# A change to a kernel

A Trainium2 kernel in Tile. Each change is traced through the code before it is run; then its result is given, and at the end why.

## The inputs

From the reference program:

~~~python
D_MODEL = 1024
BATCH = 1
SEQ = 1024
DEPTH = 1
N_META = 16
ATT_HEAD_DIM = 64
ATT_HEADS = D_MODEL // 128
ATT_WIDTH = ATT_HEADS * ATT_HEAD_DIM
Q_BLOCK = 128
SSM_WIDTH = D_MODEL // 2
SSM_GROUP_CH = 16
SSM_GROUPS = SSM_WIDTH // SSM_GROUP_CH
SSM_STATE = 64
DT_MIN = 0.001
DT_MAX = 0.1
IN_COLS = 3 * ATT_WIDTH + SSM_WIDTH + 2 * D_MODEL
MOE_GROUPS = 4
EXPERTS_PER_GROUP = 8
N_EXPERTS = MOE_GROUPS * EXPERTS_PER_GROUP
INNER_TOP_K = 2
EXPERT_FF = D_MODEL // 2
MOE_BLOCK = 128
RMS_EPS = 1e-6
NEG_BIG = -1e30
kernel_name = "hybrid_stickbreak_s5_hmoe_block"
_drawn_inputs = setup_inputs
def setup_inputs(seed: int = 0) -> dict:
    key = jax.random.key(seed)
    ks = jax.random.split(key, 32)
    nrm = jax.random.normal
    f32 = jnp.float32
    D, G, P, C, S = D_MODEL, SSM_GROUPS, SSM_STATE, SSM_GROUP_CH, SSM_WIDTH
    lam_im0 = math.pi * jnp.arange(P, dtype=f32)
    return {
        "x": nrm(ks[0], (BATCH, SEQ, D), f32),
        "meta_tokens": nrm(ks[1], (N_META, D), f32),
        "norm_mix_g": 1.0 + 0.01 * nrm(ks[2], (DEPTH, D), f32),
        "w_in": nrm(ks[3], (DEPTH, D, IN_COLS), f32) * D ** -0.5,
        "ssm_lambda_re": -0.5 + 0.01 * nrm(ks[4], (DEPTH, G, P), f32),
        "ssm_lambda_im": lam_im0 + 0.01 * nrm(ks[5], (DEPTH, G, P), f32),
        "ssm_log_dt": jax.random.uniform(ks[6], (DEPTH, G), f32, math.log(DT_MIN), math.log(DT_MAX)),
        "ssm_b_re": nrm(ks[7], (DEPTH, G, P, C), f32) * (2 * C) ** -0.5,
        "ssm_b_im": nrm(ks[8], (DEPTH, G, P, C), f32) * (2 * C) ** -0.5,
        "ssm_c_re": nrm(ks[9], (DEPTH, G, C, P), f32) * P ** -0.5,
        "ssm_c_im": nrm(ks[10], (DEPTH, G, C, P), f32) * P ** -0.5,
        "ssm_d": nrm(ks[11], (DEPTH, S), f32),
        "ssm_glu_w": nrm(ks[12], (DEPTH, S, S), f32) * S ** -0.5,
        "ssm_glu_b": 0.01 * nrm(ks[13], (DEPTH, S), f32),
        "w_branch_attn": nrm(ks[14], (DEPTH, ATT_WIDTH, D), f32) * ATT_WIDTH ** -0.5,
        "w_branch_ssm": nrm(ks[15], (DEPTH, S, D), f32) * S ** -0.5,
        "w_out": nrm(ks[16], (DEPTH, D, D), f32) * D ** -0.5,
        "norm_ffn_g": 1.0 + 0.01 * nrm(ks[17], (DEPTH, D), f32),
        "router_group_w": nrm(ks[18], (DEPTH, D, MOE_GROUPS), f32) * D ** -0.5,
        "router_group_b": 0.01 * nrm(ks[19], (DEPTH, MOE_GROUPS), f32),
        "router_expert_w": nrm(ks[20], (DEPTH, D, N_EXPERTS), f32) * D ** -0.5,
        "router_expert_b": 0.01 * nrm(ks[21], (DEPTH, N_EXPERTS), f32),
        "expert_w1": nrm(ks[22], (DEPTH, N_EXPERTS, D, EXPERT_FF), f32) * D ** -0.5,
        "expert_w3": nrm(ks[23], (DEPTH, N_EXPERTS, D, EXPERT_FF), f32) * D ** -0.5,
        "expert_w2": nrm(ks[24], (DEPTH, N_EXPERTS, EXPERT_FF, D), f32) * EXPERT_FF ** -0.5,
        "norm_final_g": 1.0 + 0.01 * nrm(ks[25], (D,), f32),
    }
def setup_inputs(seed=0):
    import zlib
    import numpy as np
    out = dict(_drawn_inputs(seed))
    spreads = {}
    factors = {'meta_tokens': 4.266,
     'norm_mix_g': 3.888,
     'ssm_lambda_re': 8.0,
     'ssm_glu_b': 7.956,
     'norm_ffn_g': 2.861,
     'router_group_b': 3.491,
     'router_expert_b': 4.307,
     'norm_final_g': 5.606}
    for name, (base, spread) in spreads.items():
        noise = np.random.default_rng([zlib.crc32(name.encode()), seed]).standard_normal(out[name].shape)
        drawn = base * np.exp(spread * noise) if base else spread * noise
        out[name] = jnp.asarray(drawn.astype(out[name].dtype))
    for name, factor in factors.items():
        out[name] = (out[name] * factor).astype(out[name].dtype)
    return out
~~~

## The kernel

This version passes the check below. Parts that the changes do not touch are left out, as marked.

~~~python
import math
from contextlib import ExitStack
import numpy as np
import concourse.bass as bass
import concourse.tile as tile
from concourse import mybir
from concourse._compat import with_exitstack
from concourse.masks import make_identity
F32 = mybir.dt.float32
F32R = mybir.dt.float32r
BF = mybir.dt.bfloat16
I32 = mybir.dt.int32
AF = mybir.ActivationFunctionType
OP = mybir.AluOpType
PSUM = bass.MemoryType.PSUM
DRAM = bass.MemoryType.DRAM
D = 1024
S = 1024
NM = 16
L = S + NM
NT = S // 128
KD = D // 128
HD = 64
G = 32
CH = 16
T = 8
NCH = L // T
NE = 32
FF = 512
EPS = 1e-6
BIG = 1.0e30
RN = 12582912.0
OOB = 1 << 24
SSM_STEPS = 26
CH3 = ((0, 352), (352, 696), (696, 1040))
CH2 = ((NM, NM + 512), (NM + 512, L))
def _f(ap):
    return ap.bitcast(F32)
def weave(main, fill, n_main, n_fill):
    done = 0
    for k in range(n_main):
        next(main, None)
        while done * n_main < (k + 1) * n_fill:
            next(fill, None)
            done += 1
def drain(*gens):
    for g in gens:
        for _ in g:
            pass
@with_exitstack
def tile_block(ctx, tc, i, out):
    nc = tc.nc
    V, A, P = nc.vector, nc.scalar, nc.gpsimd
    def pool(c, name, bufs=1, side=None, **kw):
        return c.enter_context(tc.tile_pool(name=name, bufs=bufs, side=side, reuse_waits="tile", **kw))
    def bcast(src, n):
        return bass.AP(tensor=src.tensor, offset=src.offset, ap=[[0, 128], [1, n]])
    con = pool(ctx, "con")
    dr = pool(ctx, "dr", space=DRAM)
    ident = con.tile([128, 128], F32, name="ident")
    make_identity(nc, ident)
    u_d = dr.tile([512, T, NCH], F32, name="u_d")
    y_d = dr.tile([512, T, 128], F32, name="y_d")
    attn_d = dr.tile([512, S], F32, name="attn_d")
    gate_d = dr.tile([2 * D, S], F32, name="gate_d")
    h2_d = dr.tile([S, D], F32, name="h2_d")
    hn_d = dr.tile([S, D], F32, name="hn_d")
    tab_d = dr.tile([1024, NE * 4], I32, name="tab_d")
    ye_d = dr.tile([2 * S, D], F32, name="ye_d")
    def split(h, l, src, heng=None, leng=None):
        (A if heng is None else heng).copy(h, src)
        (V if leng is None else leng).tensor_sub(l, src, _f(h))
    def rstd(p, r, ss, n):
        a = p.tile([128, 1], F32, name="rs_a")
        b = p.tile([128, 1], F32, name="rs_b")
        t = p.tile([128, 1], I32, name="rs_t")
        V.tensor_scalar(a[:n], ss[:n], 1.0 / D, EPS, op0=OP.mult, op1=OP.add)
        V.tensor_scalar(t[:n], a[:n].bitcast(I32), 1, None, op0=OP.logical_shift_right)
        V.tensor_scalar(r[:n].bitcast(I32), t[:n], -1.0, 1597463007.0, op0=OP.mult, op1=OP.add)
        for _ in range(4):
            V.scalar_tensor_tensor(b[:n], r[:n], a[:n], r[:n], op0=OP.mult, op1=OP.mult)
            V.tensor_scalar(b[:n], b[:n], -0.5, 1.5, op0=OP.mult, op1=OP.add)
            V.tensor_mul(r[:n], r[:n], b[:n])
    def norm(p, dst, x, g, n=128):
        ss = p.tile([128, 1], F32, name="ss")
        r = p.tile([128, 1], F32, name="rs_r")
        A.activation(dst[:n], x[:n], AF.Square, accum_out=ss[:n])
        rstd(p, r, ss, n)
        V.scalar_tensor_tensor(dst[:n], x[:n], r[:n], g[:n], op0=OP.mult, op1=OP.mult)
    def mm3(ps, wh, wl, xh, xl, first, last):
        nc.tensor.matmul(ps, lhsT=wh, rhs=xh, start=first, stop=False)
        nc.tensor.matmul(ps, lhsT=wh, rhs=xl, start=False, stop=False)
        nc.tensor.matmul(ps, lhsT=wl, rhs=xh, start=False, stop=last)
    with ExitStack() as ca:
        ps = pool(ca, "ps", space=PSUM)
        cw = ExitStack()
        wp = pool(cw, "wp", side="right")
        def load_w(srcs):
            r = wp.tile([128, 8, 128], F32, name="wr", bufs=3)
            k0 = 0
            for s in srcs:
                n = s.shape[1]
                nc.sync.dma_start(r[:, k0:k0 + n, :], s)
                k0 += n
            h = wp.tile([128, 8, 128], F32R, name="wh", bufs=2)
            l = wp.tile([128, 8, 128], F32R, name="wl", bufs=2)
            split(h[:, :k0], l[:, :k0], r[:, :k0])
            return h, l
        win = i["w_in"].rearrange("(k p) c -> p k c", p=128)
        gb = con.tile([128, 4], F32, name="glb")
        nc.scalar.dma_start(gb, i["glu_b"])
        ei = con.tile([128, 128], I32, name="ei")
# ... lines 113 to 115 left out
        with ExitStack() as cx:
            xp = pool(cx, "xp")
            xh = xp.tile([128, KD, L], F32R, name="xh")
            xl = xp.tile([128, KD, L], F32R, name="xl")
            gp = pool(cx, "gp", bufs=2)
            def proj(col, chunks, evac):
                h, l = load_w([win[:, :, col:col + 128]])
                for n0, n1 in chunks:
                    t = ps.tile([128, 512], F32, name="mm", bufs=3)
                    for k in range(KD):
                        mm3(t[:, :n1 - n0], h[:, k, :], l[:, k, :], xh[:, k, n0:n1], xl[:, k, n0:n1], k == 0, k == KD - 1)
                    evac(t, n0, n1)
                    yield
            def gates(ms):
                for m in ms:
                    gt = gp.tile([128, S], F32, name="gt")
                    def ev_g(t, n0, n1):
                        A.activation(gt[:, n0 - NM:n1 - NM], t[:, :n1 - n0], AF.Sigmoid)
                    yield from proj(2048 + m * 128, CH2, ev_g)
                    nc.sync.dma_start(gate_d[m * 128:m * 128 + 128, :], gt)
            with ExitStack() as c1:
                p = pool(c1, "n1", bufs=2)
                g = p.tile([128, D], F32, name="g", bufs=1)
                nc.scalar.dma_start(g, bcast(i["norm_mix_g"], D))
                def norms():
                    for t in range(NT + 1):
                        n, c0 = (128, NM + (t - 1) * 128) if t else (NM, 0)
                        x = p.tile([128, D], F32, name="x", bufs=3)
                        nc.sync.dma_start(x[:n], i["x"][(t - 1) * 128:t * 128, :] if t else i["meta"])
                        xn = p.tile([128, D], F32, name="xn")
                        norm(p, xn, x, g, n)
                        for hf in range(2):
                            tp = ps.tile([128, 4, 128], F32, name="tr", bufs=2)
                            for q in range(4):
                                k = hf * 4 + q
                                nc.tensor.transpose(tp[:, q, :n], xn[:n, k * 128:k * 128 + 128], ident[:n, :n])
                            ks = slice(hf * 4, hf * 4 + 4)
                            split(xh[:, ks, c0:c0 + n], xl[:, ks, c0:c0 + n], tp[:, :, :n])
                        yield
                def ssm_in():
                    for b in range(4):
                        ut = p.tile([128, T, NCH], F32, name="ut")
                        def ev_u(t, n0, n1):
                            A.copy(ut[:, :, n0 // T:n1 // T], t[:, :n1 - n0].rearrange("p (c t) -> p t c", t=T))
                        yield from proj(1536 + b * 128, CH3, ev_u)
                        nc.sync.dma_start(u_d[b * 128:b * 128 + 128], ut)
                drain(norms())
                drain(ssm_in())
            gen = gates(range(16))
            with ExitStack() as c2:
                weave(ssm(tc, pool(c2, "ssm"), ps, i, ident, u_d, y_d, bcast), gen, SSM_STEPS, 20)
            with ExitStack() as c3:
                ap = pool(c3, "att", bufs=2)
                st = {}
                drain(att_proj(tc, ap, ps, proj, ident, 0, st))
                for hp in range(4):
                    fill = att_proj(tc, ap, ps, proj, ident, hp + 1, st) if hp < 3 else gen
                    weave(att_pair(tc, ap, ps, ident, hp, st, attn_d), fill, 8, 8)
                    if hp < 3:
                        drain(fill)
            drain(gen)
        with ExitStack() as c4:
            mp = pool(c4, "mp")
            mh = mp.tile([128, KD, S], F32R, name="mh")
            ml = mp.tile([128, KD, S], F32R, name="ml")
            with ExitStack() as c5:
                sp = pool(c5, "sp", side="right")
                sh = sp.tile([128, 4, S], F32R, name="sh")
                sl = sp.tile([128, 4, S], F32R, name="sl")
                with ExitStack() as c6:
                    p = pool(c6, "glu", bufs=2)
                    yh = p.tile([128, 4, S], F32R, name="yh", bufs=1)
                    yl = p.tile([128, 4, S], F32R, name="yl", bufs=1)
                    yd = y_d.rearrange("f t c -> f (t c)")
                    for k in range(4):
                        y = p.tile([128, S], F32, name="y", bufs=3)
                        nc.sync.dma_start(y, yd[k * 128:k * 128 + 128, :])
                        split(yh[:, k], yl[:, k], y)
                    wg = i["glu_w"].rearrange("(k p) c -> p k c", p=128)
                    for m in range(4):
                        y = p.tile([128, S], F32, name="y", bufs=3)
                        nc.sync.dma_start(y, yd[m * 128:m * 128 + 128, :])
                        h, l = load_w([wg[:, :, m * 128:m * 128 + 128]])
                        st = p.tile([128, S], F32, name="st", bufs=1)
                        for q in range(2):
                            t = ps.tile([128, 512], F32, name="mm", bufs=3)
                            c = slice(q * 512, q * 512 + 512)
                            for k in range(4):
                                mm3(t, h[:, k, :], l[:, k, :], yh[:, k, c], yl[:, k, c], k == 0, k == 3)
                            sg = p.tile([128, 512], F32, name="sg")
                            A.activation(sg, t, AF.Sigmoid, bias=gb[:, m:m + 1])
                            V.tensor_mul(st.rearrange("p (c t) -> p t c", t=T)[:, q * 4:q * 4 + 4, :],
                                         sg.rearrange("p (t c) -> p t c", t=4),
                                         y[:, c].rearrange("p (t c) -> p t c", t=4))
                        split(sh[:, m], sl[:, m], st)
                p = pool(c5, "br", bufs=2)
                ah = p.tile([128, 4, S], F32R, name="ah", bufs=1)
                al = p.tile([128, 4, S], F32R, name="al", bufs=1)
                for k in range(4):
                    a = p.tile([128, S], F32, name="a", bufs=2)
                    nc.sync.dma_start(a, attn_d[k * 128:k * 128 + 128, :])
                    split(ah[:, k], al[:, k], a)
                wa = i["w_branch_attn"].rearrange("(k p) c -> p k c", p=128)
                wb = i["w_branch_ssm"].rearrange("(k p) c -> p k c", p=128)
                for m in range(KD):
                    h, l = load_w([wa[:, :, m * 128:m * 128 + 128], wb[:, :, m * 128:m * 128 + 128]])
                    ga = p.tile([128, S], F32, name="ga")
                    gb = p.tile([128, S], F32, name="gb")
                    nc.sync.dma_start(ga, gate_d[m * 128:m * 128 + 128, :])
                    nc.sync.dma_start(gb, gate_d[D + m * 128:D + m * 128 + 128, :])
                    for q in range(2):
                        c = slice(q * 512, q * 512 + 512)
                        t = ps.tile([128, 512], F32, name="mm", bufs=3)
                        for k in range(4):
                            mm3(t, h[:, k, :], l[:, k, :], ah[:, k, c], al[:, k, c], k == 0, k == 3)
                        t2 = ps.tile([128, 512], F32, name="qk", bufs=2)
                        for k in range(4):
                            mm3(t2, h[:, 4 + k, :], l[:, 4 + k, :], sh[:, k, c], sl[:, k, c], k == 0, k == 3)
                        V.tensor_mul(ga[:, c], ga[:, c], t)
                        V.tensor_mul(gb[:, c], gb[:, c], t2)
                        P.tensor_add(ga[:, c], ga[:, c], gb[:, c])
                        split(mh[:, m, c], ml[:, m, c], ga[:, c])
            cw.close()
            rp = pool(ctx, "raw", side="right")
            def raw(src, shape):
                r = rp.tile(shape, F32, name="r", bufs=6)
                nc.sync.dma_start(r, src)
                return r
            rt = out_proj(tc, c4, pool, ps, i, ident, mh, ml, h2_d, hn_d, tab_d, norm, split, bcast, con, raw)
    moe(tc, ctx, pool, i, ident, rt, hn_d, ye_d, tab_d, h2_d, norm, split, bcast, con, out, raw)
def ssm(tc, p, ps, i, ident, u_d, y_d, bcast):
    nc = tc.nc
    V, A, P = nc.vector, nc.scalar, nc.gpsimd
    def W(name, shape=(128, G), dt=F32, bufs=1):
        return p.tile(list(shape), dt, name=name, bufs=bufs)
    lr, li, ld = W("lr"), W("li"), W("ld")
    nc.scalar.dma_start(lr, i["lam_re"])
    nc.scalar.dma_start(li, i["lam_im"])
    nc.scalar.dma_start(ld, bcast(i["log_dt"], G))
    sg, nsg = W("sgn", (128, 1)), W("nsgn", (128, 1))
    V.memset(sg[0:64], 1.0)
    V.memset(sg[64:128], -1.0)
    V.tensor_scalar(nsg, sg, -1.0, None, op0=OP.mult)
    def rnd(o, x, scale):
        V.tensor_scalar(o, x, scale, RN, op0=OP.mult, op1=OP.add)
        V.tensor_scalar(o, o, -RN, None, op0=OP.add)
    def exp(o, x):
        k, q, a, c, e = W("ek"), W("eq"), W("ea"), W("ec"), W("ee", dt=I32)
        V.tensor_scalar(c, x, -87.0, 88.0, op0=OP.max, op1=OP.min)
        rnd(k, c, 1.0 / math.log(2))
        V.scalar_tensor_tensor(q, k, -0.693359375, c, op0=OP.mult, op1=OP.add)
        V.scalar_tensor_tensor(q, k, 2.12194440054690583e-4, q, op0=OP.mult, op1=OP.add)
        V.tensor_scalar(a, q, 1 / 5040.0, None, op0=OP.mult)
        for f in (1 / 720.0, 1 / 120.0, 1 / 24.0, 1 / 6.0, 0.5, 1.0):
            V.scalar_tensor_tensor(a, a, f, q, op0=OP.add, op1=OP.mult)
        V.tensor_scalar(a, a, 1.0, None, op0=OP.add)
        V.tensor_scalar(k, k, 127.0, 8388608.0, op0=OP.add, op1=OP.mult)
        V.tensor_copy(e, k)
        V.tensor_mul(o, a, _f(e))
    dt, th, z, mag = W("dt"), W("th"), W("z"), W("mag")
    exp(dt, ld)
    V.tensor_mul(th, li, dt)
    V.tensor_mul(z, lr, dt)
    exp(mag, z)
    k, q, s, c, q2, m = W("k"), W("q"), W("s"), W("c"), W("q2"), W("m_")
# ... lines 281 to 292 left out
    V.scalar_tensor_tensor(s, s, 1.0, q, op0=OP.add, op1=OP.mult)
# ... lines 294 to 296 left out
    V.tensor_scalar(c, c, 1.0, None, op0=OP.add)
# ... lines 298 to 303 left out
    Lr, Li = W("Lr", (128, T + 1, G)), W("Li", (128, T + 1, G))
    V.memset(Lr[:, 0], 1.0)
    V.memset(Li[:, 0], 0.0)
    V.tensor_mul(Lr[:, 1], mag, c)
    V.tensor_mul(Li[:, 1], mag, s)
    t1, t2 = W("t1", (128, 4, G)), W("t2", (128, 4, G))
    n = 1
    while n < T:
        a, b = t1[:, :n], t2[:, :n]
        ar, ai = Lr[:, 1:n + 1], Li[:, 1:n + 1]
        br, bi = (x[:, n:n + 1].to_broadcast([128, n, G]) for x in (Lr, Li))
        V.tensor_mul(a, ai, bi)
        V.tensor_mul(b, ar, br)
# ... lines 317 to 320 left out
        n *= 2
    d8 = W("d8")
    V.tensor_mul(d8, mag, mag)
    V.tensor_mul(d8, d8, d8)
    V.tensor_mul(d8, d8, d8)
    wr, wi, wt = W("wr"), W("wi"), W("wt")
    for _ in range(3):
        V.tensor_mul(wt, s, s)
        V.tensor_mul(wr, c, c)
        V.tensor_mul(wi, c, s)
        V.tensor_sub(c, wr, wt)
        V.tensor_scalar(s, wi, 2.0, None, op0=OP.mult)
    den, nr, fr, fi = W("den"), W("nr"), W("fr"), W("fi")
# ... lines 334 to 336 left out
    V.tensor_add(den, den, nr)
    V.tensor_scalar(nr, Lr[:, 1], -1.0, None, op0=OP.add)
    V.tensor_mul(fr, nr, lr)
    V.tensor_mul(a, Li[:, 1], li)
    V.tensor_add(fr, fr, a)
    V.tensor_mul(fi, Li[:, 1], lr)
    V.tensor_mul(a, nr, li)
    V.tensor_sub(fi, fi, a)
# ... lines 345 to 351 left out
    X, X2, C1, C2, BA, BB, u1 = (W(n, (128, G, CH)) for n in ("X", "X2", "C1", "C2", "BA", "BB", "u1"))
    for x, x2, src in ((X, X2, i["b"]), (C1, C2, i["c"])):
        nc.scalar.dma_start(x, src)
        nc.scalar.dma_start(x2[0:64], src[64:128])
        nc.scalar.dma_start(x2[64:128], src[0:64])
    dd = W("dd", (CH, G))
    nc.scalar.dma_start(dd, i["d_skip"])
    def b16(t):
        return t[:, :, None].to_broadcast([128, G, CH])
    V.tensor_scalar(X2, X2, nsg, None, op0=OP.mult)
    V.tensor_mul(BA, X, b16(fr))
    P.tensor_mul(u1, X2, b16(fi))
    V.tensor_add(BA, BA, u1)
    V.tensor_mul(BB, X2, b16(fr))
    P.tensor_mul(u1, X, b16(fi))
    V.tensor_sub(BB, BB, u1)
    V.tensor_scalar(C1, C1, sg, None, op0=OP.mult)
    V.tensor_scalar(C2, C2, -1.0, None, op0=OP.mult)
    N = NCH - 1
    for blk in range(4):
        gs = slice(8 * blk, 8 * blk + 8)
        def bj(t, n):
            return t[:, gs, None, :].to_broadcast([128, 8, n, CH])
        def lj(t, n, rev=False):
            v = t[:, 0:n, gs]
            if rev:
                v = v[:, ::-1, :]
            return v.rearrange("p j g -> p g j")[:, :, :, None].to_broadcast([128, 8, n, CH])
        yield
        RC, RS = W("RC", (128, 8, N)), W("RS", (128, 8, N))
        V.memset(RC[:, :, 0:1], 1.0)
# ... lines 383 to 407 left out
        E = W("E", (128, 8, 128))
        for g0 in (0, 4):
            tp = ps.tile([128, 4, 128], F32, name="tr", bufs=2)
# ... lines 411 to 413 left out
        KP = W("KP", (CH, 8, 2, 128))
        P.memset(KP[:, :, 0], 0.0)
        for g0 in (0, 4):
            tp = ps.tile([128, 4, 128], F32, name="tr", bufs=2)
# ... lines 418 to 424 left out
        M = W("M", (128, 8, 128))
# ... lines 426 to 429 left out
        U = W("U", (128, 8, NCH), bufs=2)
# ... lines 431 to 435 left out
        for g0, g1 in ((0, 3), (3, 6), (6, 8)):
            bp = ps.tile([128, 3, N], F32, name="qk", bufs=2)
# ... lines 438 to 443 left out
        V.scalar_tensor_tensor(R, m, sg, R, op0=OP.mult, op1=OP.add)
# ... lines 445 to 451 left out
        V.scalar_tensor_tensor(R, m, nsg, R, op0=OP.mult, op1=OP.add)
        yield
        Y = W("Y", (128, 8, 128), bufs=1)
        for h in range(2):
            yp = ps.tile([128, 4, 128], F32, name="mm", bufs=3)
# ... lines 457 to 464 left out
            V.tensor_mul(qq, qq, yp)
            A.activation(qq, qq, AF.Sigmoid, scale=2 * math.sqrt(2 / math.pi))
            V.tensor_mul(Y[:, h * 4:h * 4 + 4], qq, yp)
        for ti in range(T):
            nc.sync.dma_start(bass.AP(tensor=y_d.tensor, offset=y_d.offset + blk * 128 * S + ti * 128,
                                        ap=[[S, CH], [CH * S, 8], [1, 128]]), Y[ti * CH:ti * CH + CH])
def att_proj(tc, p, ps, proj, ident, hp, st):
    nc = tc.nc
    V, A, P = nc.vector, nc.scalar, nc.gpsimd
    if True:
        qs = [p.tile([128, S], F32R, name="qs", bufs=3) for _ in range(2)]
        k1 = [p.tile([128, L], F32R, name="kh", bufs=3) for _ in range(2)]
        k2 = [p.tile([128, L], F32R, name="kl", bufs=3) for _ in range(2)]
        vf = p.tile([128, L], F32, name="vf", bufs=1)
        def ev_q(t, n0, n1):
            n, m = n1 - n0, n0 - NM
            for e in range(2):
                a, b = slice(64 * e, 64 * e + 64), slice(64 - 64 * e, 128 - 64 * e)
                A.copy(qs[e][a, m:m + n], t[a, :n])
                V.tensor_sub(qs[e][b, m:m + n], t[a, :n], _f(qs[e][a, m:m + n]))
        def ev_k(t, n0, n1):
            n = n1 - n0
            for e in range(2):
                a, b = slice(64 * e, 64 * e + 64), slice(64 - 64 * e, 128 - 64 * e)
                A.copy(k1[e][a, n0:n1], t[a, :n])
                A.copy(k1[e][b, n0:n1], t[a, :n])
                V.tensor_sub(k2[e][a, n0:n1], t[a, :n], _f(k1[e][a, n0:n1]))
                V.tensor_sub(k2[e][b, n0:n1], t[a, :n], _f(k1[e][a, n0:n1]))
        def ev_v(t, n0, n1):
            A.copy(vf[:, n0:n1], t[:, :n1 - n0])
        yield from proj(hp * 128, CH2, ev_q)
        yield from proj(512 + hp * 128, CH3, ev_k)
        yield from proj(1024 + hp * 128, CH3, ev_v)
        Vt = p.tile([128, 9, 2, 2, HD], F32R, name="V", bufs=2)
        for t0 in (0, 4, 8):
            ts = range(t0, min(9, t0 + 4))
            tp = ps.tile([128, 4, 2, HD], F32, name="tr", bufs=2)
            n = 128 if t0 < 8 else NM
            for kt in ts:
                c0 = NM + kt * 128 if kt < 8 else 0
                nc.tensor.transpose(tp[:n, kt - t0].rearrange("p a b -> p (a b)"), vf[:, c0:c0 + n], ident)
            m = len(ts)
            A.copy(Vt[:n, t0:t0 + m, :, 0, :], tp[:n, :m])
            V.tensor_sub(Vt[:n, t0:t0 + m, :, 1, :], tp[:n, :m], _f(Vt[:n, t0:t0 + m, :, 0, :]))
        st[hp] = qs, k1, k2, Vt
def att_pair(tc, p, ps, ident, hp, st, attn_d):
    nc = tc.nc
    V, A, P = nc.vector, nc.scalar, nc.gpsimd
    qs, k1, k2, Vt = st[hp]
    if True:
        for e in range(2):
            ao = p.tile([64, S], F32, name="ao", bufs=1)
            for j in range(4):
                wts = []
                for qi in (2 * j, 2 * j + 1):
                    W = NM + 128 * (qi + 1)
                    be = p.tile([128, L], F32, name="be", bufs=3)
                    pr = p.tile([128, L], F32, name="pr", bufs=2)
                    nch = (W + 511) // 512
                    step = -(-W // nch // 8) * 8
                    for c0 in range(0, W, step):
                        c1 = min(W, c0 + step)
                        z = ps.tile([128, 512], F32, name="qk", bufs=2)
                        q = qs[e][:, qi * 128:qi * 128 + 128]
# ... lines 529 to 538 left out
                po = ps.tile([128, 256], F32, name="pv", bufs=1)
                q1 = 2 * j + 1
                items = [(8, 2)] + [(kt, 2) for kt in range(q1)] + [(q1, 1)]
                for b0 in range(0, len(items), 2):
                    blk = items[b0:b0 + 2]
                    tp = ps.tile([128, 2, 2, 128], F32, name="tr", bufs=2)
                    wh = p.tile([128, 2, 2, 128], F32R, name="wth", bufs=3)
                    wl = p.tile([128, 2, 2, 128], F32R, name="wtl", bufs=3)
# ... lines 547 to 556 left out
                    for n, s, q in reg:
                        A.copy(wh[:n, s, q], tp[:n, s, q])
                        V.tensor_sub(wl[:n, s, q], tp[:n, s, q], _f(wh[:n, s, q]))
                    for s, (kt, nq) in enumerate(blk):
                        n = 128 if kt < 8 else NM
                        for r, t in enumerate((wh, wl)):
                            nc.tensor.matmul(po[:, (2 - nq) * 128:256], lhsT=Vt[:n, kt, e].rearrange("p a b -> p (a b)"),
                                             rhs=t[:n, s, 2 - nq:2].rearrange("p a b -> p (a b)"),
                                             start=(b0 + s == 0 and r == 0), stop=(b0 + s == len(items) - 1 and r == 1),
                                             skip_group_check=True)
                A.copy(ao[:, j * 256:j * 256 + 256], po[64:128, :])
                V.tensor_add(ao[:, j * 256:j * 256 + 256], po[0:64, :], ao[:, j * 256:j * 256 + 256])
                if j == 3:
                    nc.sync.dma_start(attn_d[(2 * hp + e) * 64:(2 * hp + e) * 64 + 64, :], ao)
                yield
def out_proj(tc, c4, pool, ps, i, ident, mh, ml, h2_d, hn_d, tab_d, norm, split, bcast, con, raw):
    nc = tc.nc
    V, A, P = nc.vector, nc.scalar, nc.gpsimd
    p = pool(c4, "op", bufs=2)
    wo = i["w_out"].rearrange("(k p) c -> p k c", p=128)
    W = []
    for ku in range(4):
        r = raw(wo[:, ku * 2:ku * 2 + 2, :], [128, 2, D])
        h = p.tile([128, 2, D], F32R, name="woh", bufs=4)
        l = p.tile([128, 2, D], F32R, name="wol", bufs=4)
        split(h, l, r)
        W.append((h, l))
    tri = con.tile([128, 128], BF, name="tri")
    ones = con.tile([128, 128], BF, name="ones")
    V.memset(ones, 1.0)
    P.affine_select(out=tri, in_=ones, pattern=[[1, 128]], base=0, channel_multiplier=-1, compare_op=OP.is_gt, fill=0.0)
    ie = con.tile([128, NE], F32, name="ie")
    P.iota(ie, pattern=[[1, NE]], base=-64, channel_multiplier=0, allow_small_or_imprecise_dtypes=True)
    eg = con.tile([128, 4, 8], F32, name="eg")
    P.iota(eg, pattern=[[1, 4], [0, 8]], base=-64, channel_multiplier=0, allow_small_or_imprecise_dtypes=True)
    rb = con.tile([128, 36], F32, name="rb")
    nc.scalar.dma_start(rb, bcast(i["router_b"], 36))
    rw = con.tile([128, KD, 36], F32, name="rw")
    nc.scalar.dma_start(rw, i["router_w"].rearrange("(k p) c -> p k c", p=128))
    g2 = p.tile([128, D], F32, name="g2", bufs=1)
    nc.scalar.dma_start(g2, bcast(i["norm_ffn_g"], D))
    OH = con.tile([128, NT, NE], BF, name="OH")
    tok = con.tile([128, NT, 2], I32, name="tok")
    P.iota(tok, pattern=[[128, NT], [S, 2]], base=0, channel_multiplier=1)
    for t in range(NT):
            ts = slice(t * 128, t * 128 + 128)
            h2 = p.tile([128, D], F32, name="h2")
            nc.sync.dma_start(h2, i["x"][ts, :])
            os = [ps.tile([128, 512], F32, name="mm", bufs=3) for _ in range(2)]
# ... lines 606 to 615 left out
            hn = p.tile([128, D], F32, name="hn")
            norm(p, hn, h2, g2)
            nc.sync.dma_start(hn_d[ts, :], hn)
            hT = p.tile([128, KD, 128], F32, name="hT", bufs=1)
            for q in range(2):
                tp = ps.tile([128, 4, 128], F32, name="tr", bufs=2)
# ... lines 622 to 624 left out
            lp = ps.tile([128, 512], F32, name="qk", bufs=2)
# ... lines 626 to 628 left out
    lp = ps.tile([128, 512], F32, name="qk", bufs=2)
    for t in range(NT):
        nc.tensor.matmul(lp[:, :NE], lhsT=ones, rhs=OH[:, t], start=(t == 0), stop=(t == NT - 1))
    ov = con.tile([128, NE], F32, name="ov")
    cum = con.tile([128, NE], F32, name="cum")
    one = con.tile([128, NE], F32, name="one")
    nov = con.tile([128, 1], I32, name="nov")
    V.memset(one, 1.0)
    V.tensor_scalar(ov, lp[:, :NE], 1.0 / 128, -1.0 / 128 - 127.0 / 256, op0=OP.mult, op1=OP.add)
    V.tensor_scalar(ov, ov, RN, None, op0=OP.add)
    V.tensor_scalar(ov, ov, -RN, 0.0, op0=OP.add, op1=OP.max)
    V.tensor_tensor_scan(cum, one, ov, 0.0, op0=OP.mult, op1=OP.add)
    V.tensor_copy(nov, cum[:, NE - 1:NE])
    tab = con.tile([128, NE, 4], I32, name="tab")
    nc.sync.dma_start(tab, tab_d[0:128].rearrange("p (e w) -> p e w", w=4))
    return dict(tab=tab, ov=ov, cum=cum, nov=nov)
def route(nc, p, ps, t, lp, rb, ie, eg, tri, ones, OH, tok, tab_d):
    V, A, P = nc.vector, nc.scalar, nc.gpsimd
    def w(name, n, dt=F32):
        return p.tile([128, n], dt, name=name)
    lg = w("lg", 36)
    V.tensor_add(lg, lp[:, :36], rb)
    gl, el = lg[:, 0:4], lg[:, 4:36]
# ... lines 652 to 654 left out
    def first_max(vals, ids, n, mcol, c):
        V.tensor_reduce(mcol, vals, axis=mybir.AxisListType.X, op=OP.max)
        V.tensor_scalar(cd[:, :n], vals, mcol, -64.0, op0=OP.is_equal, op1=OP.mult)
        V.tensor_add(cd[:, :n], cd[:, :n], ids)
        V.tensor_reduce(c, cd[:, :n], axis=mybir.AxisListType.X, op=OP.min)
        V.tensor_scalar(c, c, 64.0, None, op0=OP.add)
# ... lines 661 to 664 left out
    V.tensor_tensor(em, el, pen, op=OP.min)
    first_max(em, ie, NE, mx[:, 1:2], c)
    V.tensor_scalar(oh1, ie, c, None, op0=OP.is_equal)
    V.scalar_tensor_tensor(em, oh1, -4 * BIG, em, op0=OP.mult, op1=OP.add)
    first_max(em, ie, NE, mx[:, 2:3], c)
    V.tensor_scalar(oh2, ie, c, None, op0=OP.is_equal)
# ... lines 671 to 675 left out
    A.activation(sb, dl, AF.Sigmoid, scale=-1.0)
# ... lines 677 to 682 left out
    rp = ps.tile([128, 512], F32, name="qk", bufs=2)
# ... lines 684 to 689 left out
        V.scalar_tensor_tensor(cd, pf, 64.0, oh, op0=OP.add, op1=OP.mult, accum_out=df[:, k:k + 1])
# ... lines 691 to 698 left out
        P.indirect_dma_start(out=rows, out_offset=bass.IndirectOffsetOnAxis(ap=di[:, k:k + 1], axis=0), in_=pay, in_offset=None)
def moe(tc, ctx, pool, i, ident, rt, hn_d, ye_d, tab_d, h2_d, norm, split, bcast, con, out, raw):
    nc = tc.nc
    V, A, P = nc.vector, nc.scalar, nc.gpsimd
    tab = rt["tab"]
    IO = bass.IndirectOffsetOnAxis
    with ExitStack() as c:
        ps = pool(c, "psb", space=PSUM)
        p = pool(c, "ex", bufs=2)
        xg = [p.tile([128, D], F32, name=f"xg{b}", bufs=1) for b in range(3)]
# ... lines 709 to 714 left out
        def unit(src, shape):
            nonlocal cnt
            r = raw(src, shape)
            h = p.tile(shape, F32R, name="h", bufs=5)
            l = p.tile(shape, F32R, name="l", bufs=5)
            split(h, l, r, leng=P if cnt % 6 == 2 else V)
            cnt += 1
            return h, l
        for e in range(NE):
# ... lines 724 to 726 left out
            xh = p.tile([128, KD, 128], F32R, name="xh")
            xl = p.tile([128, KD, 128], F32R, name="xl")
            for q in range(2):
                tp = ps.tile([128, 4, 128], F32, name="tr", bufs=2)
# ... lines 731 to 733 left out
            a1 = ps.tile([128, 512], F32, name="a1", bufs=2)
            a3 = ps.tile([128, 512], F32, name="a3", bufs=2)
# ... lines 736 to 743 left out
            s = p.tile([128, FF], F32, name="s")
# ... lines 745 to 747 left out
            hh = p.tile([128, 4, 128], F32R, name="hh")
            hl = p.tile([128, 4, 128], F32R, name="hl")
            tp = ps.tile([128, 4, 128], F32, name="tr", bufs=2)
# ... lines 751 to 753 left out
            y = p.tile([128, D], F32, name="y")
            o = [ps.tile([128, 512], F32, name=f"o{n}", bufs=1) for n in range(2)]
# ... lines 756 to 768 left out
    with ExitStack() as c:
        nov = nc.values_load(rt["nov"][0:1, 0:1], min_val=0, max_val=15)
        ps = pool(c, "psc", space=PSUM)
        p = pool(c, "ov")
        it = p.tile([128, 1], F32, name="it")
        V.memset(it, 0.0)
        pid = p.tile([128, 1], F32, name="pid")
        P.iota(pid, pattern=[[0, 1]], base=0, channel_multiplier=1, allow_small_or_imprecise_dtypes=True)
        ie = p.tile([128, 8], F32, name="kk")
        P.iota(ie, pattern=[[128, 8]], base=0, channel_multiplier=1, allow_small_or_imprecise_dtypes=True)
        with tc.For_i(0, nov, 1):
            cm, cn = p.tile([128, NE], F32, name="cm"), p.tile([128, NE], F32, name="cn")
            sc, si = p.tile([128, 24], F32, name="sc"), p.tile([128, 24], I32, name="si")
# ... lines 782 to 795 left out
            te = p.tile([128, 4], I32, name="te")
            P.indirect_dma_start(out=te, out_offset=None, in_=tab_d.rearrange("s (e w) -> (s e) w", w=4),
                                 in_offset=IO(ap=si[:, 2:3], axis=0))
            x = p.tile([128, D], F32, name="x")
# ... lines 800 to 802 left out
            a1, a3 = p.tile([128, KD, FF], F32, name="a1"), p.tile([128, KD, FF], F32, name="a3")
            a2 = p.tile([128, 4, D], F32, name="a2")
# ... lines 805 to 811 left out
            xT = p.tile([128, KD, 128], F32, name="xT")
            for q in range(2):
                tp = ps.tile([128, 4, 128], F32, name="tr")
# ... lines 815 to 817 left out
            o1, o3 = ps.tile([128, FF], F32, name="o1"), ps.tile([128, FF], F32, name="o3")
# ... lines 819 to 821 left out
            s = p.tile([128, FF], F32, name="s")
# ... lines 823 to 825 left out
            tp = ps.tile([128, 4, 128], F32, name="tr")
            for k in range(4):
                nc.tensor.transpose(tp[:, k], s[:, k * 128:k * 128 + 128], ident)
            hT = p.tile([128, 4, 128], F32, name="hT")
            V.tensor_copy(hT, tp)
            y = p.tile([128, D], F32, name="y")
            for n in range(2):
                o = ps.tile([128, 512], F32, name="o")
# ... lines 834 to 838 left out
    with ExitStack() as c:
        p = pool(c, "fin", bufs=3)
        g = p.tile([128, D], F32, name="gf", bufs=1)
        nc.scalar.dma_start(g, bcast(i["norm_final_g"], D))
        for t in range(NT):
            ts = slice(t * 128, t * 128 + 128)
            h = p.tile([128, D], F32, name="h")
            a = p.tile([128, D], F32, name="a")
            b = p.tile([128, D], F32, name="b")
# ... lines 848 to 852 left out
            y = p.tile([128, D], F32, name="y")
# ... lines 854 to 856 left out
    def cat(a, b, ax=0):
        return np.concatenate([a, b], axis=ax)
# ... lines 859 to 884 left out
def kernel(**inputs):
# ... lines 886 to 889 left out
    for name, a in _layout(inputs).items():
        a = np.ascontiguousarray(a)
        arrays[f"in_{name}_dram"] = a
        aps[name] = nc.dram_tensor(f"in_{name}_dram", a.shape, mybir.dt.from_np(a.dtype), kind="ExternalInput").ap()
    o = nc.dram_tensor("out_0_dram", (1, S, D), F32, kind="ExternalOutput").ap()
# ... lines 895 to 899 left out
~~~

## The check

Each version is built for the chip and then run in the instruction-level simulator with its race detector on. The run must end, and the outputs must be finite and agree with the reference within bounds. A version can fail by a data race, a semaphore race, a deadlock, NaN or inf, wrong values, a read of memory that it has not written, or a refusal by the build. The simulator fills memory that was never written with NaN and refuses most reads of bytes that still belong to an earlier tile. Tile gives a tile its slot at its first write; tiles of one tag take their slots in the order in which the code first writes them, while other ready work may be reordered; a deadlock over slots is found when the kernel is built. The race detector takes semaphore waits and drains, with what follows from them, as order. Queue order serves between TensorE's matmuls and transposes, except in the row-tile case below; on another engine it does not order a compute instruction's write after an earlier compute instruction's read, whatever the distance. It also counts as data races, when nothing orders them, two engines on one PSUM bank and 32-partition quadrant, reads included; two matmuls from different row tiles of one tiling mode into one bank and quadrant; and two Pool instructions in which different Q7 cores both read or both write the same 16 partitions, the cores being counted from each operand's start partition. A wait on an engine's compute instruction covers its earlier compute instructions. Most reads of SBUF or PSUM bytes last written under another tensor's name are refused, padding included.

## Change 1, to the kernel above

~~~diff
--- before.py
+++ after.py
@@ -31,7 +31,7 @@
 BIG = 1.0e30
 RN = 12582912.0
 OOB = 1 << 24
-SSM_STEPS = 26
+SSM_STEPS = 24
 CH3 = ((0, 352), (352, 696), (696, 1040))
 CH2 = ((NM, NM + 512), (NM + 512, L))
 def _f(ap):
@@ -66,6 +66,7 @@
     h2_d = dr.tile([S, D], F32, name="h2_d")
     hn_d = dr.tile([S, D], F32, name="hn_d")
     tab_d = dr.tile([1024, NE * 4], I32, name="tab_d")
+    s_d = dr.tile([512, S], F32, name="s_d")
     ye_d = dr.tile([2 * S, D], F32, name="ye_d")
     def split(h, l, src, heng=None, leng=None):
         (A if heng is None else heng).copy(h, src)
@@ -96,7 +97,7 @@
         cw = ExitStack()
         wp = pool(cw, "wp", side="right")
         def load_w(srcs):
-            r = wp.tile([128, 8, 128], F32, name="wr", bufs=3)
+            r = wp.tile([128, 8, 128], F32, name="wr", bufs=2)
             k0 = 0
             for s in srcs:
                 n = s.shape[1]
@@ -128,93 +129,80 @@
                     yield
             def gates(ms):
                 for m in ms:
-                    gt = gp.tile([128, S], F32, name="gt")
                     def ev_g(t, n0, n1):
-                        A.activation(gt[:, n0 - NM:n1 - NM], t[:, :n1 - n0], AF.Sigmoid)
+                        gt = gp.tile([128, 512], F32, name="gt")
+                        A.activation(gt, t, AF.Sigmoid)
+                        nc.sync.dma_start(gate_d[m * 128:m * 128 + 128, n0 - NM:n1 - NM], gt)
                     yield from proj(2048 + m * 128, CH2, ev_g)
-                    nc.sync.dma_start(gate_d[m * 128:m * 128 + 128, :], gt)
-            with ExitStack() as c1:
-                p = pool(c1, "n1", bufs=2)
-                g = p.tile([128, D], F32, name="g", bufs=1)
-                nc.scalar.dma_start(g, bcast(i["norm_mix_g"], D))
-                def norms():
-                    for t in range(NT + 1):
-                        n, c0 = (128, NM + (t - 1) * 128) if t else (NM, 0)
-                        x = p.tile([128, D], F32, name="x", bufs=3)
-                        nc.sync.dma_start(x[:n], i["x"][(t - 1) * 128:t * 128, :] if t else i["meta"])
-                        xn = p.tile([128, D], F32, name="xn")
-                        norm(p, xn, x, g, n)
-                        for hf in range(2):
-                            tp = ps.tile([128, 4, 128], F32, name="tr", bufs=2)
-                            for q in range(4):
-                                k = hf * 4 + q
-                                nc.tensor.transpose(tp[:, q, :n], xn[:n, k * 128:k * 128 + 128], ident[:n, :n])
-                            ks = slice(hf * 4, hf * 4 + 4)
-                            split(xh[:, ks, c0:c0 + n], xl[:, ks, c0:c0 + n], tp[:, :, :n])
-                        yield
-                def ssm_in():
-                    for b in range(4):
-                        ut = p.tile([128, T, NCH], F32, name="ut")
-                        def ev_u(t, n0, n1):
-                            A.copy(ut[:, :, n0 // T:n1 // T], t[:, :n1 - n0].rearrange("p (c t) -> p t c", t=T))
-                        yield from proj(1536 + b * 128, CH3, ev_u)
-                        nc.sync.dma_start(u_d[b * 128:b * 128 + 128], ut)
-                drain(norms())
-                drain(ssm_in())
             gen = gates(range(16))
             with ExitStack() as c2:
-                weave(ssm(tc, pool(c2, "ssm"), ps, i, ident, u_d, y_d, bcast), gen, SSM_STEPS, 20)
+                par = pool(c2, "par")
+                with ExitStack() as c1:
+                    p = pool(c1, "n1", bufs=2)
+                    g = p.tile([128, D], F32, name="g", bufs=1)
+                    nc.scalar.dma_start(g, bcast(i["norm_mix_g"], D))
+                    def norms():
+                        for t in range(NT + 1):
+                            n, c0 = (128, NM + (t - 1) * 128) if t else (NM, 0)
+                            x = p.tile([128, D], F32, name="x", bufs=3)
+                            nc.sync.dma_start(x[:n], i["x"][(t - 1) * 128:t * 128, :] if t else i["meta"])
+                            xn = p.tile([128, D], F32, name="xn")
+                            norm(p, xn, x, g, n)
+                            for hf in range(2):
+                                tp = ps.tile([128, 4, 128], F32, name="tr", bufs=2)
+                                for q in range(4):
+                                    k = hf * 4 + q
+                                    nc.tensor.transpose(tp[:, q, :n], xn[:n, k * 128:k * 128 + 128], ident[:n, :n])
+                                ks = slice(hf * 4, hf * 4 + 4)
+                                split(xh[:, ks, c0:c0 + n], xl[:, ks, c0:c0 + n], tp[:, :, :n])
+                            yield
+                    def ssm_in():
+                        for b in range(4):
+                            ut = p.tile([128, T, NCH], F32, name="ut")
+                            def ev_u(t, n0, n1):
+                                A.copy(ut[:, :, n0 // T:n1 // T], t[:, :n1 - n0].rearrange("p (c t) -> p t c", t=T))
+                            yield from proj(1536 + b * 128, CH3, ev_u)
+                            nc.sync.dma_start(u_d[b * 128:b * 128 + 128], ut)
+                    prep = {}
+                    drain(norms())
+                    sp_ = ssm_prep(tc, par, i, bcast, prep)
+                    si = ssm_in()
+                    weave(si, sp_, 12, 12)
+                    drain(si, sp_)
+                with ExitStack() as c1:
+                    sm = ssm(tc, pool(c1, "ssm"), ps, ident, u_d, y_d, prep)
+                    weave(sm, gen, SSM_STEPS, 18)
+                    drain(sm)
+            with ExitStack() as c2:
+                gl = glu(tc, pool(c2, "glu", bufs=2), ps, i, load_w, mm3, split, gb, y_d, s_d)
+                weave(gl, gen, 8, 4)
+                drain(gl)
             with ExitStack() as c3:
                 ap = pool(c3, "att", bufs=2)
                 st = {}
                 drain(att_proj(tc, ap, ps, proj, ident, 0, st))
                 for hp in range(4):
-                    fill = att_proj(tc, ap, ps, proj, ident, hp + 1, st) if hp < 3 else gen
-                    weave(att_pair(tc, ap, ps, ident, hp, st, attn_d), fill, 8, 8)
+                    pair = att_pair(tc, ap, ps, ident, hp, st, attn_d)
                     if hp < 3:
+                        fill = att_proj(tc, ap, ps, proj, ident, hp + 1, st)
+                        weave(pair, fill, 8, 9)
                         drain(fill)
+                    else:
+                        weave(pair, gen, 8, 8)
+                    drain(pair)
             drain(gen)
         with ExitStack() as c4:
             mp = pool(c4, "mp")
             mh = mp.tile([128, KD, S], F32R, name="mh")
             ml = mp.tile([128, KD, S], F32R, name="ml")
             with ExitStack() as c5:
-                sp = pool(c5, "sp", side="right")
-                sh = sp.tile([128, 4, S], F32R, name="sh")
-                sl = sp.tile([128, 4, S], F32R, name="sl")
-                with ExitStack() as c6:
-                    p = pool(c6, "glu", bufs=2)
-                    yh = p.tile([128, 4, S], F32R, name="yh", bufs=1)
-                    yl = p.tile([128, 4, S], F32R, name="yl", bufs=1)
-                    yd = y_d.rearrange("f t c -> f (t c)")
+                p = pool(c5, "br", bufs=2, side="right")
+                ah, al, sh, sl = (p.tile([128, 4, S], F32R, name=n, bufs=1) for n in ("ah", "al", "sh", "sl"))
+                for src, h, l in ((s_d, sh, sl), (attn_d, ah, al)):
                     for k in range(4):
-                        y = p.tile([128, S], F32, name="y", bufs=3)
-                        nc.sync.dma_start(y, yd[k * 128:k * 128 + 128, :])
-                        split(yh[:, k], yl[:, k], y)
-                    wg = i["glu_w"].rearrange("(k p) c -> p k c", p=128)
-                    for m in range(4):
-                        y = p.tile([128, S], F32, name="y", bufs=3)
-                        nc.sync.dma_start(y, yd[m * 128:m * 128 + 128, :])
-                        h, l = load_w([wg[:, :, m * 128:m * 128 + 128]])
-                        st = p.tile([128, S], F32, name="st", bufs=1)
-                        for q in range(2):
-                            t = ps.tile([128, 512], F32, name="mm", bufs=3)
-                            c = slice(q * 512, q * 512 + 512)
-                            for k in range(4):
-                                mm3(t, h[:, k, :], l[:, k, :], yh[:, k, c], yl[:, k, c], k == 0, k == 3)
-                            sg = p.tile([128, 512], F32, name="sg")
-                            A.activation(sg, t, AF.Sigmoid, bias=gb[:, m:m + 1])
-                            V.tensor_mul(st.rearrange("p (c t) -> p t c", t=T)[:, q * 4:q * 4 + 4, :],
-                                         sg.rearrange("p (t c) -> p t c", t=4),
-                                         y[:, c].rearrange("p (t c) -> p t c", t=4))
-                        split(sh[:, m], sl[:, m], st)
-                p = pool(c5, "br", bufs=2)
-                ah = p.tile([128, 4, S], F32R, name="ah", bufs=1)
-                al = p.tile([128, 4, S], F32R, name="al", bufs=1)
-                for k in range(4):
-                    a = p.tile([128, S], F32, name="a", bufs=2)
-                    nc.sync.dma_start(a, attn_d[k * 128:k * 128 + 128, :])
-                    split(ah[:, k], al[:, k], a)
+                        a = p.tile([128, S], F32, name="ga")
+                        nc.sync.dma_start(a, src[k * 128:k * 128 + 128, :])
+                        split(h[:, k], l[:, k], a)
                 wa = i["w_branch_attn"].rearrange("(k p) c -> p k c", p=128)
                 wb = i["w_branch_ssm"].rearrange("(k p) c -> p k c", p=128)
                 for m in range(KD):
@@ -243,7 +231,7 @@
                 return r
             rt = out_proj(tc, c4, pool, ps, i, ident, mh, ml, h2_d, hn_d, tab_d, norm, split, bcast, con, raw)
     moe(tc, ctx, pool, i, ident, rt, hn_d, ye_d, tab_d, h2_d, norm, split, bcast, con, out, raw)
-def ssm(tc, p, ps, i, ident, u_d, y_d, bcast):
+def ssm_prep(tc, p, i, bcast, out):
     nc = tc.nc
     V, A, P = nc.vector, nc.scalar, nc.gpsimd
     def W(name, shape=(128, G), dt=F32, bufs=1):
@@ -274,9 +262,11 @@
         V.tensor_mul(o, a, _f(e))
     dt, th, z, mag = W("dt"), W("th"), W("z"), W("mag")
     exp(dt, ld)
+    yield
     V.tensor_mul(th, li, dt)
     V.tensor_mul(z, lr, dt)
     exp(mag, z)
+    yield
     k, q, s, c, q2, m = W("k"), W("q"), W("s"), W("c"), W("q2"), W("m_")
     rnd(k, th, 1 / math.pi)
     p1 = np.float32(3.140625)
@@ -301,6 +291,7 @@
     V.tensor_scalar(m, m, -2.0, 1.0, op0=OP.mult, op1=OP.add)
     V.tensor_mul(s, s, m)
     V.tensor_mul(c, c, m)
+    yield
     Lr, Li = W("Lr", (128, T + 1, G)), W("Li", (128, T + 1, G))
     V.memset(Lr[:, 0], 1.0)
     V.memset(Li[:, 0], 0.0)
@@ -330,6 +321,7 @@
         V.tensor_mul(wi, c, s)
         V.tensor_sub(c, wr, wt)
         V.tensor_scalar(s, wi, 2.0, None, op0=OP.mult)
+    yield
     den, nr, fr, fi = W("den"), W("nr"), W("fr"), W("fi")
     a, b, e = t1[:, 0], t2[:, 0], t2[:, 1]
     V.tensor_mul(den, lr, lr)
@@ -349,6 +341,7 @@
         V.tensor_sub(e, t, e)
         V.tensor_mul(e, e, a)
         V.tensor_add(t, b, e)
+    yield
     X, X2, C1, C2, BA, BB, u1 = (W(n, (128, G, CH)) for n in ("X", "X2", "C1", "C2", "BA", "BB", "u1"))
     for x, x2, src in ((X, X2, i["b"]), (C1, C2, i["c"])):
         nc.scalar.dma_start(x, src)
@@ -367,6 +360,14 @@
     V.tensor_sub(BB, BB, u1)
     V.tensor_scalar(C1, C1, sg, None, op0=OP.mult)
     V.tensor_scalar(C2, C2, -1.0, None, op0=OP.mult)
+    out.update(c=c, s=s, Lr=Lr, Li=Li, d8=d8, BA=BA, BB=BB, C1=C1, C2=C2, sg=sg, nsg=nsg, dd=dd)
+def ssm(tc, p, ps, ident, u_d, y_d, prep):
+    nc = tc.nc
+    V, A, P = nc.vector, nc.scalar, nc.gpsimd
+    c, s, Lr, Li, d8, BA, BB, C1, C2, sg, nsg, dd = (
+        prep[n] for n in ("c", "s", "Lr", "Li", "d8", "BA", "BB", "C1", "C2", "sg", "nsg", "dd"))
+    def W(name, shape=(128, G), dt=F32, bufs=1):
+        return p.tile(list(shape), dt, name=name, bufs=bufs)
     N = NCH - 1
     for blk in range(4):
         gs = slice(8 * blk, 8 * blk + 8)
@@ -468,13 +469,42 @@
         for ti in range(T):
             nc.sync.dma_start(bass.AP(tensor=y_d.tensor, offset=y_d.offset + blk * 128 * S + ti * 128,
                                         ap=[[S, CH], [CH * S, 8], [1, 128]]), Y[ti * CH:ti * CH + CH])
+def glu(tc, p, ps, i, load_w, mm3, split, gb, y_d, s_d):
+    nc = tc.nc
+    V, A, P = nc.vector, nc.scalar, nc.gpsimd
+    yh = p.tile([128, 4, S], F32R, name="yh", bufs=1)
+    yl = p.tile([128, 4, S], F32R, name="yl", bufs=1)
+    yd = y_d.rearrange("f t c -> f (t c)")
+    for k in range(4):
+        y = p.tile([128, S], F32, name="y", bufs=3)
+        nc.sync.dma_start(y, yd[k * 128:k * 128 + 128, :])
+        split(yh[:, k], yl[:, k], y)
+    yield
+    wg = i["glu_w"].rearrange("(k p) c -> p k c", p=128)
+    for m in range(4):
+        y = p.tile([128, S], F32, name="y", bufs=3)
+        nc.sync.dma_start(y, yd[m * 128:m * 128 + 128, :])
+        h, l = load_w([wg[:, :, m * 128:m * 128 + 128]])
+        st = p.tile([128, S], F32, name="st")
+        for q in range(2):
+            t = ps.tile([128, 512], F32, name="mm", bufs=3)
+            c = slice(q * 512, q * 512 + 512)
+            for k in range(4):
+                mm3(t, h[:, k, :], l[:, k, :], yh[:, k, c], yl[:, k, c], k == 0, k == 3)
+            sg = p.tile([128, 512], F32, name="sg")
+            A.activation(sg, t, AF.Sigmoid, bias=gb[:, m:m + 1])
+            V.tensor_mul(st.rearrange("p (c t) -> p t c", t=T)[:, q * 4:q * 4 + 4, :],
+                         sg.rearrange("p (t c) -> p t c", t=4),
+                         y[:, c].rearrange("p (t c) -> p t c", t=4))
+            yield
+        nc.sync.dma_start(s_d[m * 128:m * 128 + 128, :], st)
 def att_proj(tc, p, ps, proj, ident, hp, st):
     nc = tc.nc
     V, A, P = nc.vector, nc.scalar, nc.gpsimd
     if True:
-        qs = [p.tile([128, S], F32R, name="qs", bufs=3) for _ in range(2)]
-        k1 = [p.tile([128, L], F32R, name="kh", bufs=3) for _ in range(2)]
-        k2 = [p.tile([128, L], F32R, name="kl", bufs=3) for _ in range(2)]
+        qs = [p.tile([128, S], F32R, name="qs", bufs=4) for _ in range(2)]
+        k1 = [p.tile([128, L], F32R, name="kh", bufs=4) for _ in range(2)]
+        k2 = [p.tile([128, L], F32R, name="kl", bufs=4) for _ in range(2)]
         vf = p.tile([128, L], F32, name="vf", bufs=1)
         def ev_q(t, n0, n1):
             n, m = n1 - n0, n0 - NM
@@ -513,7 +543,6 @@
     qs, k1, k2, Vt = st[hp]
     if True:
         for e in range(2):
-            ao = p.tile([64, S], F32, name="ao", bufs=1)
             for j in range(4):
                 wts = []
                 for qi in (2 * j, 2 * j + 1):
@@ -564,10 +593,10 @@
                                              rhs=t[:n, s, 2 - nq:2].rearrange("p a b -> p (a b)"),
                                              start=(b0 + s == 0 and r == 0), stop=(b0 + s == len(items) - 1 and r == 1),
                                              skip_group_check=True)
-                A.copy(ao[:, j * 256:j * 256 + 256], po[64:128, :])
-                V.tensor_add(ao[:, j * 256:j * 256 + 256], po[0:64, :], ao[:, j * 256:j * 256 + 256])
-                if j == 3:
-                    nc.sync.dma_start(attn_d[(2 * hp + e) * 64:(2 * hp + e) * 64 + 64, :], ao)
+                ao = p.tile([64, 256], F32, name="ao")
+                A.copy(ao, po[64:128, :])
+                V.tensor_add(ao, po[0:64, :], ao)
+                nc.sync.dma_start(attn_d[(2 * hp + e) * 64:(2 * hp + e) * 64 + 64, j * 256:j * 256 + 256], ao)
                 yield
 def out_proj(tc, c4, pool, ps, i, ident, mh, ml, h2_d, hn_d, tab_d, norm, split, bcast, con, raw):
     nc = tc.nc
~~~

### Trace

1. The diff, hunk by hunk:
   - `SSM_STEPS` goes from 26 to 24. A DRAM tile `s_d` [512, S] is added. `wr` goes from 3 slots to 2.
   - `gt` becomes [128, 512], allocated inside `ev_g`, with one DMA per chunk.
   - `par` opens outside `n1`. `ssm` is split into `ssm_prep` and `ssm`. `ssm_in` is woven with the preparation.
   - `glu` becomes a generator that stores to `s_d` and is woven with `gen` before attention.
   - `qs`, `kh` and `kl` go from 3 slots to 4. `ao` becomes [64, 256] in 2 slots, with a DMA per `j`. The fill count becomes 9.
   - `br` moves to the right side. `sh`, `sl`, `ah` and `al` are loaded from DRAM through tag `ga`.

2. Gates. `CH2` is (16, 528) and (528, 1040), so both chunks are 512 wide. `A.activation(gt, t, AF.Sigmoid)` therefore reads the full [128, 512] bank, all written by the `mm3` group. The DMA targets columns 0:512, then 512:1024. Each `ga`/`gb` load later reads a whole row block, and both halves have a writer once `drain(gen)` has run. `ev_g` closes over `m`, but `m` advances only after both chunks. This closes.

3. Is `gen` ever left holding weights that block `load_w`? `wh` and `wl` have two slots, and each `m` of `gen` takes two steps. The SSM weave makes 18 calls, so `gen` pauses after both chunks of m=8.
   - GLU weave k=0: the `y` loads, then `gen` loads m=9 (weights A) and runs chunk 0. k=1: `glu` m=0 loads B, q=0. k=2: q=1, then `gen` runs chunk 1 with A.
   - k=3: `glu` m=1 loads C. A's last use already stands earlier in the code, so its slot can be freed without C. k=4: q=1, then `gen` m=10 loads D.
   - k=5: m=2 loads E in C's place. k=6: q=1, and `gen` finishes D. k=7: m=3 loads F.
   - `drain(gl)` runs F's second half and the last `s_d` store.

   At most two sets are live, and no first write needs a later use. `gen` has made 22 calls, again a whole `m`, so `att_proj` finds no weights held. `wr` is consumed by `split` at once, so two slots suffice. No cycle.

4. The preparation. `si` yields 4 × 3 = 12 times, and the prep has five added yields. Spare calls return `None`, the sixth call of `sp_` in the weave reaches `out.update(...)`, and `drain(si, sp_)` emits the last `u_d` DMA. The dictionary is filled before `ssm` unpacks it on its first `next`. `c` and `s` are passed after the three doublings, as the loop used them before. The closures `norms` and `ssm_in` use `p` and `g` while those names still mean the `n1` pool. Lines 383 to 451 are partly left out; the printed ones and the one just behind them use `sg` and `nsg`, both of which are passed. `m` in the `R` lines takes a [128, 8, N] operand, so the [128, G] prep `m` does not fit there.

5. Lifetimes of the pools. `par` belongs to `c2` and stays open across both `c1` blocks. `n1` closes before `ssm` opens, so the stack order holds. Tiles of `par` are created after `n1` opens, just as `con` tiles are created after other pools. `drain(sm)` runs the remainder whether or not 24 steps cover it.

6. `glu` data. `y_d` is stored from `Y` through a `bass.AP` on `y_d.tensor`, and `yd` now reads it soon afterwards instead of after attention. Could that read overtake the stores? Both sides are accesses to the same DRAM tile, and Tile tracks RAW dependencies by access history and emits the semaphores. The Trainium skill, on DMA, says that queue order does not order such a pair and that a completion wait is needed; that wait comes from the tracked dependency, not from the old distance. For `st`, q=0 fills t 0..3 and q=1 fills t 4..7 of the `p t c` view, so all 1024 columns are written before the DMA. Four `m` cover 512 rows of `s_d`. The `gb` passed is the `glb` tile, since its name is rebound only later. `y` rotates three slots, with `y[m]` last read at q=1.

7. Attention. `att_proj` yields 2 + 3 + 3 = 8 times, so a ninth call runs the transposes and sets `st[hp]`. At k=0, 0 < 9 and 8 < 9 give two calls; at k=7 the ninth comes. The V tag has two slots, for `hp` and `hp+1`, and `hp-1` is already finished. Four `qs` slots hold two pairs. `ao`: the copy from `po[64:128]` writes all [64, 256], the add follows it through `ao`, and the DMA covers columns j*256 onward. Four `j` fill the 1024 columns of `attn_d`. `po` is read by ScalarE and then VectorE, ordered by `ao`.

8. Space in attention, in bytes. `qs` 16384, `kh` 16640, `kl` 16640, `vf` 4160, V 18432, `ao` 2048, `be` 12480, `pr` 8320, `wth` and `wtl` 12288: total 107392. `xh` and `xl` add 66560, `wp` 24576, `gp` 4096, giving 202624. Printed `con` tiles are `ident` and `ei` 1024, `rw` 1152, and `OH`, `tab`, `tri`, `ones` and small ones near 2400, about 4.6 KB in all. That is near 207200 against the roughly 212992 the Trainium skill gives for SBUF, some 5.7 KB spare. The earlier version sums to 200448 plus the same `con`, so the growth is 2176. Tiles in the omitted lines of `att_pair` could narrow this; nothing printed exceeds it.

9. Other phases. GLU takes 57344, less than attention. `n1` with `par` (near 21 KB) is about 33 KB plus 21 KB. `br` with `wp` on the right is 81920 + 24576, against `mp` 65536 on the left. `br` closes in `c5` before `cw.close()`, so the right side closes in order. PSUM stays at `mm` 3, `tr` 2, `qk` 2, `pv` 1, exactly eight banks.

10. The `ga` tag. Eight loads pass through two slots, each read by `split` before the loop over `m` takes the tag. `sh` and `sl` come from `s_d`, `ah` and `al` from `attn_d`, with every row and column written. `split` keeps its operands: ScalarE and VectorE on SBUF.

11. Weighing. No step led to a fault. The riskiest new access is `glu`'s early read of `y_d` right after the SSM stores, closed by Tile's dependency on that DRAM tile; the next is the attention space sum, which fits on the printed lines. The forecast is that the version passes.

Verdict before the run: it passes the check (chance of passing: 82 in 100).

### Result

The version passed the check.

## Why change 1 passed

A near version produced NaN or inf:

~~~text
NonfiniteError: u_d_65 has 16640 nan elements, 100%
~~~

From that version to this one:

~~~diff
--- before.py
+++ after.py
@@ -167,6 +167,7 @@
                     drain(norms())
                     sp_ = ssm_prep(tc, par, i, bcast, prep)
-                    weave(ssm_in(), sp_, 12, 12)
-                    drain(sp_)
+                    si = ssm_in()
+                    weave(si, sp_, 12, 12)
+                    drain(si, sp_)
                 with ExitStack() as c1:
                     sm = ssm(tc, pool(c1, "ssm"), ps, ident, u_d, y_d, prep)
@@ -186,4 +187,5 @@
                         fill = att_proj(tc, ap, ps, proj, ident, hp + 1, st)
                         weave(pair, fill, 8, 9)
+                        drain(fill)
                     else:
                         weave(pair, gen, 8, 8)
~~~

The easiest place to break is the tail of a generator. In `ssm_in` the store `nc.sync.dma_start(u_d[b * 128:b * 128 + 128], ut)` stands after `yield from proj(...)`. `CH3` has three chunks, so four blocks give exactly 12 yields, and the store for b=3 needs a thirteenth call.

`weave(si, sp_, 12, 12)` calls `si` 12 times. The line that keeps it right is `drain(si, sp_)`, which resumes `si` and emits the store of rows 384 to 511.

The near version wove an unnamed `ssm_in()` and drained only `sp_`, so that last store was never issued. Its message, `u_d_65 has 16640 nan elements, 100%`, fits: 16640 is 16 × 8 × 130, the 16 channels of each of 8 groups by `NCH`, likely one of the loads of the last block into `U`; that load is left out. The kernel before change 1 ran `drain(ssm_in())`, which protected it.

The rule comes from the code (a Python generator runs only as far as it is advanced) and from the check, which fills unwritten memory with NaN.

On a chip. No chip run of this version is shown, and a pass in the simulator leaves that open.

The trace in hindsight. The forecast was right. Step 4 decided it: "si yields 4 × 3 = 12 times" and `drain(si, sp_)` "emits the last `u_d` DMA". Recounting gives the same numbers, among them 202624 and 200448 bytes for attention, 57344 for GLU, nine fill calls and eight PSUM banks.

Step 11 named the early `y_d` read and the attention space as riskiest, while the near run broke at the tail that step 4 had closed in one clause. Step 4 on the left-out use of `m`, and step 8 on the tiles in the omitted lines of `att_pair`, rested on unseen code. The pass settles the space doubt and the slot order of step 3 for the build, and the `y_d` order in the simulator only.

To carry over. When a drained generator is woven with a fixed number of calls, count its yields and look for statements after the last one; if the calls equal the yields, that tail runs only if the generator is kept and drained.
